# A change to a kernel

A Trainium2 kernel in Tile for eight cores. Each change is traced through the code before it is run; then its result is given, and at the end why.

## The inputs

From the reference program:

~~~python
D_MODEL = 1024
BATCH = 1
SEQ = 256
DEPTH = 2
GRID_W = 64
CTX_LEN = 256
N_MOD = 9
D_FF = 2816
N_BRANCH = 4
BRANCH_WIDTH = D_MODEL // 2
GLA_HEADS = 4
GLA_DV = BRANCH_WIDTH // GLA_HEADS
GLA_DK = GLA_DV // 2
GLA_RANK = 16
GLA_NORMALIZER = 16.0
GLA_CHUNK = 64
SGU_GROUPS = 4
SGU_GC = BRANCH_WIDTH // SGU_GROUPS
SGU_CHUNK = 128
FNET_GROUPS = 4
FNET_GC = BRANCH_WIDTH // FNET_GROUPS
CONV_TAPS = 3
EPS = 1e-6
IN_SIZES = (GLA_HEADS * GLA_DK, GLA_HEADS * GLA_DK, BRANCH_WIDTH, BRANCH_WIDTH, 2 * GLA_RANK,
            BRANCH_WIDTH, BRANCH_WIDTH, BRANCH_WIDTH, BRANCH_WIDTH, BRANCH_WIDTH, BRANCH_WIDTH)
COL_Q = GLA_HEADS * GLA_DK
COL_K = 2 * GLA_HEADS * GLA_DK
COL_V = COL_K + BRANCH_WIDTH
COL_R = COL_V + BRANCH_WIDTH
COL_A = COL_R + 2 * GLA_RANK
IN_WIDTH = COL_A + 6 * BRANCH_WIDTH
kernel_name = 'hybrid_gla_sgu_fnet_conv_dit_block'
_drawn_inputs = setup_float32
def setup_float32(seed: int = 0) -> dict:
    key = jax.random.key(0)
    ks = jax.random.split(key, 22)
    def nrm(k, shape, scale):
        return scale * jax.random.normal(k, shape, jnp.float32)
    return {
        'x': nrm(ks[0], (BATCH, SEQ, D_MODEL), 1.0),
        'c': nrm(ks[1], (BATCH, D_MODEL), 1.0),
        'ctx': nrm(ks[2], (BATCH, CTX_LEN, D_MODEL), 1.0),
        'c_ctx': nrm(ks[3], (D_MODEL,), 1.0),
        'w_ada': nrm(ks[4], (DEPTH, D_MODEL, N_MOD * D_MODEL), 0.5 * D_MODEL ** -0.5),
        'b_ada': nrm(ks[5], (DEPTH, N_MOD * D_MODEL), 0.02),
        'g_norm': 1.0 + nrm(ks[6], (DEPTH, 3, D_MODEL), 0.05),
        'w_ff1': nrm(ks[7], (DEPTH, 2, D_MODEL, D_FF), D_MODEL ** -0.5),
        'w_ff3': nrm(ks[8], (DEPTH, 2, D_MODEL, D_FF), D_MODEL ** -0.5),
        'w_ff2': nrm(ks[9], (DEPTH, 2, D_FF, D_MODEL), D_FF ** -0.5),
        'w_in': nrm(ks[10], (DEPTH, D_MODEL, IN_WIDTH), D_MODEL ** -0.5),
        'w_gla_a2': nrm(ks[11], (DEPTH, 2, GLA_RANK, GLA_HEADS * GLA_DK), GLA_RANK ** -0.5),
        'b_gla_a2': 2.0 + nrm(ks[12], (DEPTH, 2, GLA_HEADS * GLA_DK), 0.1),
        'g_gla_norm': 1.0 + nrm(ks[13], (DEPTH, GLA_HEADS, GLA_DV), 0.05),
        'w_sgu': nrm(ks[14], (DEPTH, SGU_GROUPS, SGU_CHUNK, SGU_CHUNK), 0.5 * SGU_CHUNK ** -0.5),
        'b_sgu': 1.0 + nrm(ks[15], (DEPTH, SGU_GROUPS, SGU_CHUNK), 0.1),
        'w_conv': nrm(ks[16], (DEPTH, CONV_TAPS, BRANCH_WIDTH), CONV_TAPS ** -0.5),
        'w_branch': nrm(ks[17], (DEPTH, N_BRANCH, BRANCH_WIDTH, D_MODEL), BRANCH_WIDTH ** -0.5),
        'w_gate': nrm(ks[18], (DEPTH, N_BRANCH, D_MODEL, D_MODEL), D_MODEL ** -0.5),
        'b_gate': nrm(ks[19], (DEPTH, N_BRANCH, D_MODEL), 0.02),
        'w_out': nrm(ks[20], (DEPTH, D_MODEL, D_MODEL), D_MODEL ** -0.5),
        'g_final': 1.0 + nrm(ks[21], (D_MODEL,), 0.05),
    }
def setup_float32(seed=0):
    import zlib
    import numpy as np
    out = dict(_drawn_inputs(seed))
    spreads = {}
    factors = {'b_gla_a2': 53.184, 'g_gla_norm': 7.203, 'b_gate': 8.0, 'w_gla_a2': 8.0, 'b_sgu': 2.702}
    for name, (base, spread) in spreads.items():
        noise = np.random.default_rng([zlib.crc32(name.encode()), seed]).standard_normal(out[name].shape)
        drawn = base * np.exp(spread * noise) if base else spread * noise
        out[name] = jnp.asarray(drawn.astype(out[name].dtype))
    for name, factor in factors.items():
        out[name] = (out[name] * factor).astype(out[name].dtype)
    return out
def setup_inputs():
    return {k: jnp.asarray(v).astype(jnp.bfloat16) for k, v in setup_float32(0).items()}
~~~

## The kernel

This version passes the check below. Parts that the changes do not touch are left out, as marked.

~~~python
import numpy as np
import ml_dtypes
import concourse.bass as bass
from concourse import mybir
BF = mybir.dt.bfloat16
F32 = mybir.dt.float32
ACT = mybir.ActivationFunctionType
ALU = mybir.AluOpType
# ... lines 9 to 15 stand in the diff
        "x": (None, eight, None),
        "ctx": (None, eight, None),
        "w_ff1": (None, None, None, eight),
        "w_ff3": (None, None, None, eight),
        "w_ff2": (None, None, eight, None),
    }
def _constants():
    P = 128
    t = np.arange(P)
    S, T = t[:, None], t[None, :]
    mf, mb, masks_f, masks_b = [], [], [], []
    for h in LEVELS:
# ... lines 28 to 30 left out
        mf.append(np.where(query, (S >= mid) & (S <= T), (S > T) & (S < mid)))
        mb.append(np.where(~query, (S >= T) & (S < mid), (S >= mid) & (S < T)))
        same = (S // (2 * h)) == (T // (2 * h))
        masks_f.append(same & (S < mid) & (T >= mid))
        masks_b.append(same & (S >= mid) & (T < mid))
    mf.append(S <= T)
    mb.append(S >= T)
# ... lines 38 to 41 left out
    cs = np.concatenate([np.cos(ang), np.sin(ang)], axis=1)
    parts = dict(
        ident=eye,
# ... lines 45 to 50 left out
        mf=np.concatenate(mf, axis=1),
        mb=np.concatenate(mb, axis=1),
        masks=np.concatenate(masks, axis=1),
    )
    offs, cols, o = {}, [], 0
    for k, v in parts.items():
# ... lines 57 to 59 left out
        cols.append(v)
    table = np.concatenate(cols, axis=1).astype(ml_dtypes.bfloat16)
    cl = []
    for half in range(2):
# ... lines 64 to 67 left out
        for f, sg in ((np.cos, 1.0), (np.sin, -1.0)):
            for src in (own, other):
                blocks.append(sg * sc * f(2 * np.pi * np.outer(src, own) / 256))
        cl.append(np.concatenate(blocks, axis=1))
# ... lines 72 to 83 left out
def kernel(tc, ins, outs):
    nc = tc.nc
    V, A, PE, SP, PO = nc.vector, nc.scalar, nc.tensor, nc.sync, nc.gpsimd
    offs, table, cl_np, vec_np = _constants()
    tab_d = nc.inline_tensor(table, name="k_tab")
    cl_d = nc.inline_tensor(cl_np, name="k_cl")
    vec_d = nc.inline_tensor(vec_np, name="k_vec")
    from contextlib import ExitStack
    es = ExitStack()
    with es:
        cpool = es.enter_context(tc.sbuf_pool(name="const", bufs=1))
        wpool = es.enter_context(tc.sbuf_pool(name="wts", bufs=1))
# ... lines 96 to 102 stand in the diff
            with tc.collective(replica_groups=GROUPS, shared_outs=[dst], sems=1, stream=stream) as cc:
                (recv,) = cc.sems
                inc = cc.remote_dma_broadcast_einops(dst, src, remote_sem=recv, repeat="R p f -> S p R f")
                cc.wait_inc(recv, inc, acquire=[dst])
        def alltoall(dst, src, stream):
            with tc.collective(replica_groups=GROUPS, shared_outs=[dst], sems=1, stream=stream) as cc:
                (recv,) = cc.sems
                inc = cc.remote_dma_broadcast_einops(dst, src, remote_sem=recv, rearrange="R p S f -> S p R f")
                cc.wait_inc(recv, inc, acquire=[dst])
        A.preload_act_table_set("natural_log_exp_and_others")
        pid = SP.partition_id()
# ... lines 114 to 121 left out
        def wload(out, in_, n, free=False):
            kk = out.shape[1]
            step = (kk + n - 1) // n
            for i in range(0, kk, step):
# ... lines 126 to 130 left out
                        reason="dma pacing",
                    )
                flow.append(ins_)
        tab = cpool.tile([128, table.shape[1]], BF, name="tab")
        early = offs["cs"][0]
        A.dma_start(out=tab[:, :early], in_=tab_d[:, :early])
        def C(k):
            a, b = offs[k]
            return tab[:, a:b]
        crow = cpool.tile([16, 128], BF, name="crow")
        SP.dma_start(out=crow[0:8, :], in_=ins["c"][0, :].rearrange("(k p) -> k p", p=128))
# ... lines 142 to 148 stand in the diff
        wada[0, 0] = wpool.tile([128, 8, 256], BF, name="wada00", tag="wada0")
        SP.dma_start(
            out=wada[0, 0][:],
            in_=ins["w_ada"][0, :, bass.ds(pid * 256, 256)].rearrange("(k p) c -> p k c", p=128),
        )
        vra = cpool.tile([128, 128], BF, name="vra")
        A.dma_start(out=vra[0:72, :], in_=ins["b_ada"][0].rearrange("(r p) -> r p", p=128))
        A.dma_start(out=vra[72:120, :], in_=ins["g_norm"].rearrange("l n (k p) -> (l n k) p", p=128))
        vrb = cpool.tile([128, 128], BF, name="vrb")
        A.dma_start(out=vrb[0:72, :], in_=ins["b_ada"][1].rearrange("(r p) -> r p", p=128))
        A.dma_start(out=vrb[72:80, :], in_=ins["g_final"].rearrange("(k p) -> k p", p=128))
        ffw = {}
        def load_ffn(l, j):
            a = wpool.tile([128, 8, 352], BF, name="w1", tag="w1", bufs=2)
            b = wpool.tile([128, 8, 352], BF, name="w3", tag="w3", bufs=2)
            c = wpool.tile([128, 3, 1024], BF, name="w2", tag="w2", bufs=2)
# ... lines 165 to 175 left out
        vec = cpool.tile([128, 6], F32, name="vec")
        SP.dma_start(out=vec[:], in_=vec_d[bass.ds(half, 1)].rearrange("o p c -> (o p) c"))
        cl = cpool.tile([128, 4, 128], BF, name="cl")
# ... lines 179 to 192 left out
        def load_mixer(l):
# ... lines 194 to 206 left out
            d["wa2"] = cpool.tile([128, 128], BF, name=f"wa2_{l}")
            PO.memset(d["wa2"][:], 0.0)
            d["ba2"] = cpool.tile([1, 2, 64], BF, name=f"ba2_{l}")
# ... lines 210 to 216 left out
            d["ws"] = cpool.tile([128, 128], BF, name=f"ws_{l}")
            SP.dma_start(out=d["ws"][:], in_=ins["w_sgu"][l, bass.ds(grp, 1)].rearrange("o i j -> (o i) j"))
            d["bs"] = cpool.tile([1, 128], BF, name=f"bs_{l}")
# ... lines 220 to 236 left out
        for s in range(2):
            pt = ps([128, 8, 32], BF)
            for k in range(8):
                PE.transpose(pt[:, k, :], xrow[s][:, k * 128 : (k + 1) * 128], C("ident")[0:32, 0:32])
            t = cpool.tile([128, 8, 32], F32, name=f"sT{s}")
            V.tensor_copy(t[:], pt[:])
            sT.append(t)
        epsc = cpool.tile([128, 1], F32, name="epsc")
        V.memset(epsc[:], EPS)
        def sig_into(o, x, scale=-1.0, bias=0.0):
            A.activation(o, x, ACT.Exp, scale=scale, bias=bias)
            A.activation(o, o, ACT.Ln, bias=1.0)
            A.activation(o, o, ACT.Exp, scale=-1.0)
        def rsqrt(y, x):
            A.activation(y, x, ACT.Ln, bias=epsc[:])
            A.activation(y, y, ACT.Exp, scale=-0.5)
        pt = ps([128, 16], BF)
# ... lines 254 to 270 stand in the diff
            t = cpool.tile([128, rows], F32, name=nm)
            V.tensor_copy(t[:], p[:, 0:rows])
            return t
# ... lines 274 to 300 stand in the diff
                bias.unsqueeze(2).to_broadcast([128, 8 * ntile, 2]), ALU.add,
            )
            mods[l, part] = m
        def mod_scale(l, n, sc):
            a = cpool.tile([128, 8, 2], F32, name=f"A{l}{n}")
            V.scalar_tensor_tensor(
                a[:], sc, 1.0, hold["gnorm"][:, l, n, :].unsqueeze(2).to_broadcast([128, 8, 2]), ALU.add, ALU.mult
            )
            return a
        def mod_first(l):
            m = mods[l, 0]
            mod[l, 0] = [mod_scale(l, 0, m[:, 8:16, :]), m[:, 0:8, :], None]
        def mod_rest(l):
            m = mods[l, 1]
            g0 = cpool.tile([128, 8, 2], F32, name=f"G{l}0")
            V.tensor_scalar(g0[:], m[:, 0:8, :], 0.5, None, ALU.mult)
            mod[l, 0][2] = g0
            mod[l, 1] = [mod_scale(l, 1, m[:, 16:24, :]), m[:, 8:16, :], m[:, 24:32, :]]
            g2 = cpool.tile([128, 8, 2], F32, name=f"G{l}2")
            V.tensor_scalar(g2[:], m[:, 48:56, :], 0.5, None, ALU.mult)
# ... lines 321 to 324 left out
        def spawn(prio, gen, at=0.0):
            tasks.append([prio, len(tasks), gen, at, None])
        def run():
            now = 0.0
            while tasks:
                def ready(t):
                    if t[4] is not None:
# ... lines 332 to 334 left out
                cand = [(r, t) for r, t in cand if r is not None]
# ... lines 336 to 356 left out
        clock = [0.0]
        def signal(ev, lat=0.0):
            events[ev] = clock[0] + lat
        U = 0.12
        def rms(s):
            sq = apool.tile([128, 8, 32], BF, name="sq", tag=f"sq{s}")
            A.activation(sq[:], sT[s][:], ACT.Square)
            pm = ps([128, 32])
            for k in range(8):
                PE.matmul(pm[:], C("onesd"), sq[:, k, :], start=(k == 0), stop=(k == 7))
# ... lines 367 to 393 stand in the diff
                    dt = 2 * b + d
                    for k in range(nk):
                        PE.matmul(p[:, d, :], lhs(k, dt), mov(k), start=(k == 0), stop=(k == nk - 1))
                for d in range(2):
                    dt = 2 * b + d
                    o = snd[:, :, dt, :]
                    i = p[:, d, :].rearrange("p (s t) -> p s t", t=32)
                    g = G[:, dt, s : s + 1]
                    if d == 0:
                        V.tensor_scalar(o, i, g, None, ALU.mult)
                    else:
                        A.activation(o, i, ACT.Copy, scale=g)
                if b < 3:
                    yield (2 * nk * U, 0)
            if done:
                signal(done)
            rcv = xpool.tile([128, 8, 8, 32], BF, name="yrcv", tag=f"rcv{s}", bufs=2)
            alltoall(rcv[:].rearrange("p r d t -> p r (d t)"), snd[:].rearrange("p r d t -> p r (d t)"), s)
            yield (2 * nk * U, 3.6)
            p = ps([128, 8, 32])
            for r in range(8):
                PE.matmul(p[:], C("ident"), rcv[:, r], start=(r == 0), stop=(r == 7))
            V.tensor_tensor(sT[s][:], sT[s][:], p[:], ALU.add)
            yield (8 * U, 1.1)
        def t_ffn(s, l, j, n, done=None):
# ... lines 419 to 439 stand in the diff
                lambda k: gT[0 : kw[k], k, :], done,
            )
        def transp(dst, src, rows=128):
            PE.transpose(dst, src, C("ident")[0:rows, 0:rows])
        def t_gla_prep(s, l, natural, g):
            d = mxw[l]
            pa = ps([128, 256])
            o = pa[:].rearrange("p (r t) -> p r t", t=32)
            for k in range(8):
                q = k % 4
                PE.matmul(
                    o[32 * q : 32 * q + 32], d["wa"][:, k, :], hT[s][:, :, k, :],
                    start=(k < 4), stop=(k >= 4), skip_group_check=True,
                )
            if natural:
# ... lines 455 to 468 stand in the diff
                V.tensor_copy(kT[64:128, 0, :], pqk[64:128, order[0]])
                V.tensor_scalar(qT[0:64, :], pqk[0:64, order[0]], 0.125, None, ALU.mult)
                V.tensor_scalar(qT[64:128, :], pqk[0:64, order[0]], 0.125, None, ALU.mult)
            yield (8 * U, 0)
            pl = ps([128, 2, 128])
            for o in range(2):
                PE.matmul(pl[:, o, :], aT[:, o, :], d["wa2"][:], start=True, stop=False)
# ... lines 476 to 489 stand in the diff
            V.tensor_tensor(gl[:].rearrange("p o r c -> p (o r c)"), gg[:], ghf, ALU.subtract)
# ... lines 491 to 501 stand in the diff
                        for r, nm in enumerate(("mf", "mb")):
                            mv = C(nm)[:, b * 512 : (b + 1) * 512]
                            PE.matmul(
                                pe[64 * r : 64 * r + 64, :], src[:, 0, r, :], mv, start=st, stop=not st,
                                skip_group_check=True,
                            )
                    A.activation(
                        E[:, 4 * b : 4 * b + 4, :].rearrange("p l t -> p (l t)"), pe[:], ACT.Exp, scale=1.0 / 16
                    )
                g["E"] = E
            pk = ps([128, 2, 2, 64])
            for r, mk in enumerate(("mkf", "mkb")):
                PE.matmul(pk[:, :, r, :], C(mk), gh[:, :, r, :], start=True, stop=False)
                PE.matmul(pk[:, :, r, :], C(mk), gl[:, :, r, :], start=False, stop=True)
            pt = ps([128, 2])
# ... lines 517 to 527 stand in the diff
            yield (0.4 if natural else 1.6, 2.0)
        def final_state(l, kv_own, kv_oth, tot, ci):
            tt = apool.tile([128, 2], F32, name="tt", tag="tt")
            V.tensor_tensor(tt[:, 0:1], tot[:, 1:2], vec[:, ci + 1 : ci + 2], ALU.mult)
            V.tensor_tensor(tt[:, 1:2], tot[:, 0:1], vec[:, ci : ci + 1], ALU.mult)
            te = apool.tile([128, 2], F32, name="te", tag="te")
            A.activation(te[:], tt[:], ACT.Exp, scale=1.0 / 16)
            s1 = apool.tile([128, 128], F32, name="s1", tag="s1")
            V.tensor_scalar(s1[:], kv_own, te[:, 0:1], None, ALU.mult)
            s0 = cpool.tile([128, 128], F32, name=f"s0_{l}")
            V.scalar_tensor_tensor(s0[:], kv_oth, te[:, 1:2], s1[:], ALU.mult, ALU.add)
            hold["s0", l] = s0
            signal(f"state{l}", 1.5)
        def t_ctx_state(l):
            d = mxw[l]
            g = {}
            pvf = ps([128, 256])
            proj(pvf[:], lambda k: d["wv"][:, k, :], 1)
            vf = apool.tile([128, 2, 128], BF, name="vf", tag="vf")
            A.copy(vf[:].rearrange("p o t -> p (o t)"), pvf[:])
            yield (8 * U, 0)
# ... lines 549 to 551 left out
            pv = ps([128, 2, 128], BF)
            for o in range(2):
                transp(pv[:, o, :], vf[:, o, :])
            vt = apool.tile([128, 2, 128], BF, name="vt", tag="vt1")
            A.copy(vt[:], pv[:])
            yield (0.15, 0)
            yield from prep
            pkv = ps([128, 2, 128])
            for o in range(2):
                PE.matmul(pkv[:, o, :], g["kh"][:, o].rearrange("p r c -> p (r c)"), vt[:, o, :], start=True, stop=True)
            final_state(l, pkv[:, 0, :], pkv[:, 1, :], g["tot"], 4)
# ... lines 563 to 569 stand in the diff
                A.copy(snd[:, b, 0, :], p[:])
                V.tensor_copy(snd[:, b, 1, 0:128], p[:, 128:256])
                V.tensor_copy(snd[:, b, 1, 128:256], p[:, 0:128])
                if b < 3:
                    yield (8 * U, 0)
            rcv = xpool.tile([128, 8, 2, 128], BF, name="prcv", tag=f"rcv{s}", bufs=2)
            alltoall(
                rcv[:].rearrange("p r o t -> p r (o t)"), snd[:].rearrange("p g h t -> p (g h) t"), s
            )
            x["rcv"] = rcv
            signal(x["ev"] + "p", 3.8 + 8 * U)
            yield (8 * U, 0)
        def t_gates(s, l, x):
# ... lines 583 to 585 left out
            for b in range(2):
                for ct in range(2):
                    p = ps([128, 256])
                    proj(p[:], lambda k: d["wg"][:, b, k, ct * 128 : (ct + 1) * 128], s)
                    i = 4 * l + 2 * b + ct
                    e = apool.tile([128, 256], F32, name="ge", tag="ge", bufs=2)
                    A.activation(e[:], p[:], ACT.Exp, bias=hold["bg"][:, i : i + 1], scale=-1.0)
                    A.activation(e[:], e[:], ACT.Ln, bias=1.0)
                    A.activation(th[:, b, ct, :], e[:], ACT.Exp, scale=-1.0)
                    yield (8 * U, 0)
            signal(x["ev"] + "g")
        def t_gla(s, l, x):
            br = x["br"]
# ... lines 599 to 609 stand in the diff
                for r in range(2):
                    n = 8 if r == 0 else 7
                    lo = 64 * r
                    pS = ps([128, 4, 128])
                    w = min(4, n - 4 * b)
                    for i in range(w):
                        lv = 4 * b + i
                        if lv < 7:
                            PE.matmul(pS[:, i, :], K[lo : lo + 64, lv, :], Q[lo : lo + 64, lv, :], start=True, stop=True)
                        else:
                            PE.matmul(pS[:, i, :], kT[0:64, 0, :], qT[0:64, :], start=True, stop=True)
                    a = 8 * r + 4 * b
                    V.tensor_tensor(MA[:, a : a + w, :], pS[:, 0:w, :], masks[:, a : a + w, :], ALU.mult)
            yield (0.5, 0)
            yield x["ev"] + "p"
            rcv = x["rcv"]
            pv = ps([128, 2, 128], BF)
            for o in range(2):
# ... lines 628 to 656 stand in the diff
                yield (0.0, 1.5)
            po = ps([128, 128])
# ... lines 659 to 670 stand in the diff
            transp(pT[:], on[:])
            V.scalar_tensor_tensor(br[:, 0, :], pT[:], hold["ggla"][:, l : l + 1], sr[:], ALU.mult, ALU.mult)
            yield (0.1, 0)
            signal(x["ev"] + "o", 0.4)
        def t_rest(s, l, x):
            d = mxw[l]
            br = x["br"]
            yield x["ev"] + "p"
# ... lines 679 to 709 stand in the diff
                    zp[:, 0, 0:1], rcv[:, 6, 1, 127:128], vec[:, 2:3], rcv[:, 7, 1, 127:128], ALU.mult, ALU.mult
                )
                V.scalar_tensor_tensor(
                    zp[:, 0, 129:130], rcv[:, 6, 1, 0:1], vec[:, 3:4], rcv[:, 7, 1, 0:1], ALU.mult, ALU.mult
                )
                taps = [zp[:, :, i : i + 128] for i in range(3)]
                shp = [128, 1, 128]
            y = apool.tile(shp, F32, name="cy", tag=f"cy{s}")
            V.tensor_scalar(y[:], taps[0], cw[:, 3 * l : 3 * l + 1], None, ALU.mult)
            for i in (1, 2):
                V.scalar_tensor_tensor(y[:], taps[i], cw[:, 3 * l + i : 3 * l + i + 1], y[:], ALU.mult, ALU.add)
            V.tensor_tensor(r2(br[:, 3, :]), y[:], r2(rcv[:, 5, 0, :]), ALU.mult)
            yield (0.35, 1.5)
            pf = ps([128, 128])
            i = 0
            for f in range(2):
                for o in range(2):
                    PE.matmul(
                        pf[:], xc[:, o, f * 128 : (f + 1) * 128], cl[:, 2 * f + o, :], start=(i == 0), stop=(i == 3)
                    )
                    i += 1
            A.copy(br[:, 2, :], pf[:])
            yield (0.25, 0.8)
            pS = ps([128, 128])
            PE.matmul(pS[:], z[:], d["wsT"][:], start=True, stop=False)
            PE.matmul(pS[:], C("ones")[0:1, :], d["bs"][:], start=False, stop=True)
            V.tensor_tensor(br[:, 1, :], rcv[:, 2, 0, :], pS[:], ALU.mult)
            yield (0.15, 0)
            signal(x["ev"] + "r", 0.4)
        def t_back(s, l, x, done):
            d = mxw[l]
# ... lines 741 to 747 stand in the diff
                )
            rcv = xpool.tile([128, 8, 2, 128], BF, name="brcv", tag=f"rcv{s}", bufs=2)
            alltoall(
                rcv[:].rearrange("p r b t -> p r (b t)"), snd[:].rearrange("p b q t -> p (b q) t"), s
            )
            yield (0.0, 4.2)
            yield x["ev"] + "g"
            th = x["th"]
            m = apool.tile([128, 2, 256], BF, name="m", tag=f"m{s}")
            for ct in range(2):
                tm = []
                for b in range(2):
                    p = ps([128, 2, 128])
                    for g in range(4):
                        PE.matmul(
                            p[:], d["wbr"][:, b, g, ct * 128 : (ct + 1) * 128], rcv[:, 2 * g : 2 * g + 2, b, :],
# ... lines 764 to 766 left out
                    V.tensor_tensor(t[:], th[:, b, ct, :], p[:].rearrange("p h t -> p (h t)"), ALU.mult)
                    tm.append(t)
                V.tensor_tensor(m[:, ct, :], tm[0][:], tm[1][:], ALU.add)
                yield (8 * U, 1.0 if ct else 0.0)
            yield from t_tail(
# ... lines 772 to 775 left out
        def t_mixer(s, l, pr, done):
# ... lines 777 to 780 left out
            yield from t_front(s, l, x)
            yield pr[2]
            yield from t_back(s, l, x, done)
        def mixer_consts(l):
            d = mxw[l]
            p = ps([128, 128], BF)
            transp(p[:], d["ws"][:])
            d["wsT"] = cpool.tile([128, 128], BF, name=f"wsT{l}")
            V.tensor_copy(d["wsT"][:], p[:])
        def setup_b():
            vtb = vec_t(vrb, 96, "vtb")
            hold["vtb"] = vtb
            hold["gfin"] = vtb[:, 72:80]
            bg = cpool.tile([128, 8], F32, name="bg")
            V.tensor_scalar(bg[:], vtb[:, 80:88], -1.0, None, ALU.mult)
# ... lines 796 to 826 stand in the diff
            load_ffn(0, 1)
            wada[1, 0] = wpool.tile([128, 8, 256], BF, name="wada10", tag="wada0")
            wada[1, 1] = wpool.tile([128, 8, 896], BF, name="wada11", tag="wada")
            wload(wada[1, 0][:], ins["w_ada"][1, :, bass.ds(pid * 256, 256)].rearrange("(k p) c -> p k c", p=128), 2)
            wload(
                wada[1, 1][:], ins["w_ada"][1, :, bass.ds(pid * 896 + 2048, 896)].rearrange("(k p) c -> p k c", p=128), 4
            )
            load_ffn(1, 0)
            signal("wada1", 22.0)
            yield "wada1"
            yield from t_ada1()
            yield "x00_0"
            yield "x00_1"
            load_mixer(1)
            signal("mx1")
            yield "f01_0"
            yield "f01_1"
# ... lines 844 to 851 stand in the diff
            yield "ffw01"
            yield from t_ffn(0, 0, 1, 2, "f01_0")
            yield "ada1"
            yield from t_norm(0, 1, 0)
            yield from t_ffn(0, 1, 0, 0)
            yield from t_norm(0, 1, 1)
            yield "mx1"
            mixer_consts(1)
            yield from t_mixer(0, 1, (1, 6, 1), "x10_0")
            yield from t_norm(0, 1, 2)
# ... lines 862 to 869 stand in the diff
            yield from t_norm(1, 0, 2)
            yield "ffw01"
            yield from t_ffn(1, 0, 1, 2, "f01_1")
            yield "ada1"
            yield from t_norm(1, 1, 0)
            yield from t_ffn(1, 1, 0, 0)
# ... lines 876 to 881 stand in the diff
        spawn(2, t_ada0(), 3.0)
        spawn(4, t_load_ada1())
        run()
        rstd = rms(0)
        xa = apool.tile([128, 8, 32], F32, name="xa", tag="xa0")
        V.tensor_tensor(xa[:], sT[0][:], hold["gfin"].unsqueeze(2).to_broadcast([128, 8, 32]), ALU.mult)
        xo = apool.tile([128, 8, 32], BF, name="xo", tag="xo")
        V.tensor_tensor(xo[:], xa[:], rstd, ALU.mult)
        pf = ps([32, 8, 128], BF)
        for k in range(8):
# ... lines 892 to 897 left out
~~~

## The check

Each version is built for the chip and then run in the instruction-level simulator with its race detector on. The run must end, and the outputs must be finite and agree with the reference within bounds. A version can fail by a data race, a semaphore race, a deadlock, NaN or inf, wrong values, a read of memory that it has not written, or a refusal by the build. The simulator fills memory that was never written with NaN and refuses most reads of bytes that still belong to an earlier tile. Tile gives a tile its slot at its first write; tiles of one tag take their slots in the order in which the code first writes them, while other ready work may be reordered; a deadlock over slots is found when the kernel is built. The race detector takes semaphore waits and drains, with what follows from them, as order. Queue order serves between TensorE's matmuls and transposes, except in the row-tile case below; on another engine it does not order a compute instruction's write after an earlier compute instruction's read, whatever the distance. It also counts as data races, when nothing orders them, two engines on one PSUM bank and 32-partition quadrant, reads included; two matmuls from different row tiles of one tiling mode into one bank and quadrant; and two Pool instructions in which different Q7 cores both read or both write the same 16 partitions, the cores being counted from each operand's start partition. A wait on an engine's compute instruction covers its earlier compute instructions. Most reads of SBUF or PSUM bytes last written under another tensor's name are refused, padding included.

## Change 1, to the kernel above

~~~diff
--- before.py
+++ after.py
@@ -9,7 +9,6 @@
 GROUPS = [list(range(8))]
 EPS = 1e-6
 LEVELS = (64, 32, 16, 8, 4, 2, 1)
-DBG = None
 def input_shard_spec():
     eight = ("core_a", "core_b", "hbm")
     return {
@@ -96,7 +95,7 @@
         apool = es.enter_context(tc.sbuf_pool(name="acts", bufs=1))
         xpool = es.enter_context(tc.sbuf_pool(name="xch", bufs=1))
         ppool = es.enter_context(tc.psum_pool(name="ps", bufs=8))
-        es.enter_context(tc.manual_schedule(engines={mybir.EngineType.PE}))
+        es.enter_context(tc.manual_schedule(engines={mybir.EngineType.PE, mybir.EngineType.Activation, mybir.EngineType.DVE}))
         def ps(shape, dt=F32):
             return ppool.tile(shape, dt, name="ps", tag="ps")
         def allgather(dst, src, stream):
@@ -142,7 +141,7 @@
         A.dma_start(out=crow[8:16, :], in_=ins["c_ctx"].rearrange("(k p) -> k p", p=128))
         xrow = []
         for s, nm in enumerate(("x", "ctx")):
-            t = xpool.tile([32, 1024], BF, name="xrow", tag=f"snd{s}", bufs=2)
+            t = xpool.tile([32, 1024], BF, name="xrow", tag=f"snd{s}")
             A.dma_start(out=t[:], in_=ins[nm][0])
             xrow.append(t)
         wada = {}
@@ -254,17 +253,11 @@
         PE.transpose(pt[:], crow[:], C("ident")[0:16, 0:16])
         csg = cpool.tile([128, 16], F32, name="csg")
         sig_into(csg[:], pt[:])
-        csp = cpool.tile([128, 8, 32], BF, name="csp")
-        V.memset(csp[:], 0.0)
+        csp = cpool.tile([128, 8, 2], BF, name="csp")
         V.tensor_tensor(
-            csp[:, :, 0:2].rearrange("p k s -> p s k"),
+            csp[:].rearrange("p k s -> p s k"),
             csg[:].rearrange("p (s k) -> p s k", s=2), pt[:].rearrange("p (s k) -> p s k", s=2), ALU.mult,
         )
-        sel = cpool.tile([128, 2], F32, name="sel")
-        for s in range(2):
-            V.tensor_reduce(
-                sel[:, s : s + 1], C("ident")[:, s:128:32], axis=mybir.AxisListType.X, op=ALU.add
-            )
         def vec_t(src, rows, nm):
             p = ps([128, 128], BF)
             PE.transpose(p[:, 0:rows], src[0:rows, :], C("ident")[0:rows, 0:rows])
@@ -274,27 +267,18 @@
         hold, mod, hT, mods = {}, {}, {}, {}
         def adaln_mm(l, part, ntile):
             w = wada[l, part]
-            n = ntile * 128
-            row = apool.tile([128, n], F32, name="mrow", tag="mrow")
-            for c0 in range(0, n, 512):
-                cw = min(512, n - c0)
-                p = ps([128, 512])
-                for k in range(8):
-                    q = k % 4
-                    PE.matmul(
-                        p[32 * q : 32 * q + 32, 0:cw], csp[:, k, :], w[:, k, c0 : c0 + cw],
-                        start=(k < 4), stop=(k >= 4), skip_group_check=True,
-                    )
-                V.tensor_copy(row[:, c0 : c0 + cw], p[:, 0:cw])
-            return row
-        def adaln_out(l, part, ntile, row, bias):
             pt = ps([128, ntile, 2])
             for t in range(ntile):
-                PE.matmul(pt[:, t, :], row[:, t * 128 : (t + 1) * 128], sel[:], start=True, stop=True)
+                for k in range(8):
+                    PE.matmul(
+                        pt[:, t, :], w[:, k, t * 128 : (t + 1) * 128], csp[:, k, :], start=(k == 0), stop=(k == 7)
+                    )
             snd = cpool.tile([128, ntile * 2], F32, name=f"msnd{l}{part}")
             V.tensor_copy(snd[:], pt[:].rearrange("p t s -> p (t s)"))
             rcv = cpool.tile([128, 8, ntile * 2], F32, name=f"mrcv{l}{part}")
             allgather(rcv[:], snd[:], "m")
+            return rcv
+        def adaln_out(l, part, ntile, rcv, bias):
             m = cpool.tile([128, 8 * ntile, 2], F32, name=f"mod{l}{part}")
             V.tensor_tensor(
                 m[:], rcv[:].rearrange("p r (t s) -> p (r t) s", s=2),
@@ -367,27 +351,27 @@
             rstd = apool.tile([128, 32], F32, name="rstd", tag=f"rstd{s}")
             rsqrt(rstd[:], pm[:])
             return rstd[:].unsqueeze(1).to_broadcast([128, 8, 32])
-        def norm_gather(s, l, n):
+        def norm_gather(s, l, n, rstd=None):
             sc, sh = mod[l, n][0], mod[l, n][1]
-            rstd = rms(s)
+            rstd = rms(s) if rstd is None else rstd
             xa = apool.tile([128, 8, 32], F32, name="xa", tag=f"xa{s}")
             V.tensor_tensor(xa[:], sT[s][:], bcast(sc[:], s), ALU.mult)
             x2 = apool.tile([128, 8, 32], F32, name="x2", tag=f"x2{s}")
             V.tensor_tensor(x2[:], xa[:], rstd, ALU.mult)
             h = apool.tile([128, 8, 32], BF, name="hs", tag=f"hs{s}")
             V.tensor_tensor(h[:], x2[:], bcast(sh, s), ALU.add)
-            t = xpool.tile([128, 8, 8, 32], BF, name="hT", tag=f"hT{s}", bufs=2)
+            t = xpool.tile([128, 8, 8, 32], BF, name="hT", tag=f"hT{s}")
             allgather(t[:].rearrange("p r k t -> p r (k t)"), h[:].rearrange("p k t -> p (k t)"), s)
             hT[s] = t
         def proj(out, w, s):
             o = out.rearrange("p (r t) -> p r t", t=32)
             for k in range(8):
                 PE.matmul(o, w(k), hT[s][:, :, k, :], start=(k == 0), stop=(k == 7))
-        def t_norm(s, l, n):
-            norm_gather(s, l, n)
+        def t_norm(s, l, n, rstd=None):
+            norm_gather(s, l, n, rstd)
             yield (0.25, 5.2)
         def t_tail(s, G, nk, lhs, mov, done=None):
-            snd = xpool.tile([128, 8, 8, 32], BF, name="ysnd", tag=f"snd{s}", bufs=2)
+            snd = xpool.tile([128, 8, 8, 32], BF, name="ysnd", tag=f"snd{s}")
             for b in range(4):
                 p = ps([128, 2, 256])
                 for d in range(2):
@@ -419,21 +403,21 @@
             w1, w3, w2 = ffw[l, j]
             gT = apool.tile([128, 3, 256], BF, name="gT", tag=f"gT{s}")
             sp = ((0, 128), (128, 128), (256, 96))
-            sas = []
-            for m, (m0, mw) in enumerate(sp):
-                pa = ps([128, 256])
-                proj(pa[0:mw], lambda k: w1[:, k, m0 : m0 + mw], s)
-                sa = apool.tile([128, 256], F32, name="sa", tag="sa", bufs=4)
-                sig_into(sa[0:mw], pa[0:mw])
-                V.tensor_tensor(sa[0:mw], sa[0:mw], pa[0:mw], ALU.mult)
-                sas.append(sa)
-                yield (8 * U, 0)
-            for m, (m0, mw) in enumerate(sp):
-                pb = ps([128, 256])
-                proj(pb[0:mw], lambda k: w3[:, k, m0 : m0 + mw], s)
-                V.tensor_tensor(gT[0:mw, m, :], sas[m][0:mw], pb[0:mw], ALU.mult)
-                yield (8 * U, 0.4 if m == 2 else 0)
+            sas = {}
+            for w, m in ((0, 0), (0, 1), (1, 0), (0, 2), (1, 1), (1, 2)):
+                m0, mw = sp[m]
+                p = ps([128, 256])
+                proj(p[0:mw], lambda k: (w1, w3)[w][:, k, m0 : m0 + mw], s)
+                if w == 0:
+                    sa = sas[m] = apool.tile([128, 256], F32, name="sa", tag=f"sa{s}", bufs=2)
+                    sig_into(sa[0:mw], p[0:mw])
+                    V.tensor_tensor(sa[0:mw], sa[0:mw], p[0:mw], ALU.mult)
+                else:
+                    V.tensor_tensor(gT[0:mw, m, :], sas[m][0:mw], p[0:mw], ALU.mult)
+                yield (8 * U, 0.4 if (w, m) == (1, 2) else 0)
             kw = (128, 128, 96)
+            if (l, j) == (0, 0):
+                yield "ada0"
             yield from t_tail(
                 s, mod[l, n][2], 3,
                 lambda k, dt: w2[0 : kw[k], k, dt * 128 : (dt + 1) * 128],
@@ -455,14 +439,14 @@
                 order = [slice(0, 128), slice(128, 256)]
             else:
                 order = [bass.ds(vhalf * 128, 128), bass.ds((1 - vhalf) * 128, 128)]
-            aT = apool.tile([128, 2, 128], BF, name="aT", tag="aT")
+            aT = apool.tile([128, 2, 128], BF, name="aT", tag=f"aT{s}")
             for o in range(2):
                 V.tensor_copy(aT[:, o, :], pa[:, order[o]])
             yield (3 * U, 0)
             pqk = ps([128, 256])
             proj(pqk[:], lambda k: d["wqk"][:, k, :], s)
-            kT = apool.tile([128, 2, 128], BF, name="kT", tag="kT")
-            qT = apool.tile([128, 128], BF, name="qT", tag="qT")
+            kT = apool.tile([128, 2, 128], BF, name="kT", tag=f"kT{s}")
+            qT = apool.tile([128, 128], BF, name="qT", tag=f"qT{s}")
             for o in range(2):
                 V.tensor_copy(kT[0:64, o, :], pqk[64:128, order[o]])
             if not natural:
@@ -476,14 +460,14 @@
                 PE.matmul(
                     pl[:, o, :], C("ones")[0:1, :], d["ba2"][:].rearrange("o r c -> o (r c)"), start=False, stop=True
                 )
-            ab = apool.tile([128, 256], F32, name="ab", tag="ab")
+            ab = apool.tile([128, 256], F32, name="ab", tag=f"ab{s}")
             plf = pl[:].rearrange("p o c -> p (o c)")
             A.activation(ab[:], plf, ACT.Abs)
             A.activation(ab[:], ab[:], ACT.Exp, scale=-1.0)
             A.activation(ab[:], ab[:], ACT.Ln, bias=1.0)
-            gg = apool.tile([128, 256], F32, name="gg", tag="gg")
-            gh = apool.tile([128, 2, 2, 64], BF, name="gh", tag="gh")
-            gl = apool.tile([128, 2, 2, 64], BF, name="gl", tag="gl")
+            gg = apool.tile([128, 256], F32, name="gg", tag=f"gg{s}")
+            gh = apool.tile([128, 2, 2, 64], BF, name="gh", tag=f"gh{s}")
+            gl = apool.tile([128, 2, 2, 64], BF, name="gl", tag=f"gl{s}")
             ghf = gh[:].rearrange("p o r c -> p (o r c)")
             V.scalar_tensor_tensor(ghf, plf, 0.0, ab[:], ALU.min, ALU.subtract)
             V.scalar_tensor_tensor(gg[:], plf, 0.0, ab[:], ALU.min, ALU.subtract)
@@ -491,11 +475,11 @@
             pkt = ps([128, 2, 64], BF)
             for o in range(2):
                 transp(pkt[:, o, :], kT[0:64, o, :], 64)
-            kt = apool.tile([128, 2, 64], BF, name="kt", tag="kt")
+            kt = apool.tile([128, 2, 64], BF, name="kt", tag=f"kt{s}")
             V.tensor_copy(kt[:], pkt[:])
             yield (0.4, 3.2)
             if not natural:
-                E = apool.tile([128, 8, 128], BF, name="E", tag="E")
+                E = apool.tile([128, 8, 128], BF, name="E", tag=f"E{s}")
                 for b in range(2):
                     pe = ps([128, 512])
                     for src, st in ((gh, True), (gl, False)):
@@ -517,11 +501,11 @@
             for o in range(2):
                 PE.matmul(pt[:, o : o + 1], gh[:, o].rearrange("p r c -> p (r c)"), C("ones")[:, 0:1], start=True, stop=False)
                 PE.matmul(pt[:, o : o + 1], gl[:, o].rearrange("p r c -> p (r c)"), C("ones")[:, 0:1], start=False, stop=True)
-            ek = apool.tile([128, 2, 2, 64], BF, name="ek", tag="ek")
+            ek = apool.tile([128, 2, 2, 64], BF, name="ek", tag=f"ek{s}")
             A.activation(ek[:], pk[:], ACT.Exp, scale=1.0 / 16)
-            tot = apool.tile([128, 2], F32, name="tot", tag="tot")
+            tot = apool.tile([128, 2], F32, name="tot", tag=f"tot{s}")
             V.tensor_copy(tot[:], pt[:])
-            kh = apool.tile([128, 2, 2, 64], BF, name="kh", tag="kh")
+            kh = apool.tile([128, 2, 2, 64], BF, name="kh", tag=f"kh{s}")
             for r in range(2):
                 V.tensor_tensor(kh[:, :, r, :], ek[:, :, r, :], kt[:], ALU.mult)
             g.update(kh=kh, tot=tot, kT=kT, qT=qT)
@@ -563,7 +547,7 @@
             yield (0.15, 0)
         def t_front(s, l, x):
             d = mxw[l]
-            snd = xpool.tile([128, 4, 2, 256], BF, name="psnd", tag=f"snd{s}", bufs=2)
+            snd = xpool.tile([128, 4, 2, 256], BF, name="psnd", tag=f"snd{s}")
             for b in range(4):
                 p = ps([128, 256])
                 proj(p[:], lambda k: d["wty"][:, k, b * 128 : (b + 1) * 128], s)
@@ -599,11 +583,11 @@
             g = {}
             yield from t_gla_prep(s, l, False, g)
             E, kh, tot, kT, qT = (g[k] for k in ("E", "kh", "tot", "kT", "qT"))
-            Q = apool.tile([128, 8, 128], BF, name="Q", tag="Q")
-            K = apool.tile([128, 7, 128], BF, name="K", tag="K")
+            Q = apool.tile([128, 8, 128], BF, name="Q", tag=f"Q{s}")
+            K = apool.tile([128, 7, 128], BF, name="K", tag=f"K{s}")
             V.tensor_tensor(Q[:], E[:], qT[:].unsqueeze(1).to_broadcast([128, 8, 128]), ALU.mult)
             V.tensor_tensor(K[:], E[:, 0:7, :], kT[:, 0:1, :].to_broadcast([128, 7, 128]), ALU.mult)
-            MA = apool.tile([128, 15, 128], BF, name="MA", tag="MA")
+            MA = apool.tile([128, 15, 128], BF, name="MA", tag=f"MA{s}")
             masks = C("masks").rearrange("p (b t) -> p b t", t=128)
             yield (0.0, 0.8)
             for b in range(2):
@@ -628,29 +612,29 @@
                 transp(pv[:, o, :], rcv[:, 0, o, :])
             vt = apool.tile([128, 2, 128], BF, name="vt", tag=f"vt{s}")
             A.copy(vt[:], pv[:])
-            rt = apool.tile([128, 128], F32, name="rt", tag="rt")
+            rt = apool.tile([128, 128], F32, name="rt", tag=f"rt{s}")
             sig_into(rt[:], rcv[:, 1, 0, :])
-            sr = apool.tile([128, 128], F32, name="sr", tag="sr")
+            sr = apool.tile([128, 128], F32, name="sr", tag=f"sr{s}")
             V.tensor_tensor(sr[:], rt[:], rcv[:, 1, 0, :], ALU.mult)
             yield (0.15, 0.5)
             pkv = ps([128, 2, 128])
             for o in range(2):
                 if o == 1 or s == 1:
                     PE.matmul(pkv[:, o, :], kh[:, o].rearrange("p r c -> p (r c)"), vt[:, o, :], start=True, stop=True)
-            Si = apool.tile([128, 128], BF, name="Si", tag="Si")
+            Si = apool.tile([128, 128], BF, name="Si", tag=f"Si{s}")
             if s == 1:
                 V.tensor_scalar(Si[:], pkv[:, 1, :], vec[:, 0:1], None, ALU.mult)
                 final_state(l, pkv[:, 0, :], pkv[:, 1, :], tot, 0)
                 yield (0.15, 2.0)
             else:
-                kvo = apool.tile([128, 128], F32, name="kvo", tag="kvo")
+                kvo = apool.tile([128, 128], F32, name="kvo", tag=f"kvo{s}")
                 V.tensor_copy(kvo[:], pkv[:, 1, :])
-                te = apool.tile([128, 1], F32, name="tex", tag="tex")
+                te = apool.tile([128, 1], F32, name="tex", tag=f"tex{s}")
                 A.activation(te[:], tot[:, 1:2], ACT.Exp, scale=1.0 / 16)
                 yield (0.1, 0)
                 yield f"state{l}"
                 s0 = hold["s0", l]
-                t1 = apool.tile([128, 128], F32, name="sm1", tag="sm1")
+                t1 = apool.tile([128, 128], F32, name="sm1", tag=f"sm1{s}")
                 V.scalar_tensor_tensor(t1[:], s0[:], te[:], kvo[:], ALU.mult, ALU.add)
                 V.tensor_tensor(t1[:], t1[:], s0[:], ALU.subtract)
                 V.scalar_tensor_tensor(Si[:], t1[:], vec[:, 0:1], s0[:], ALU.mult, ALU.add)
@@ -659,12 +643,12 @@
             for b in range(15):
                 PE.matmul(po[:], MA[:, b, :], vt[:, 0, :], start=(b == 0), stop=False)
             PE.matmul(po[:], Q[:, 7, :], Si[:], start=False, stop=True)
-            ss = apool.tile([128, 1], F32, name="oss", tag="oss")
-            sq = apool.tile([128, 128], F32, name="osq", tag="osq")
+            ss = apool.tile([128, 1], F32, name="oss", tag=f"oss{s}")
+            sq = apool.tile([128, 128], F32, name="osq", tag=f"osq{s}")
             A.activation(sq[:], po[:], ACT.Square, scale=128.0 ** -0.5, accum_out=ss[:])
-            rs = apool.tile([128, 1], F32, name="ors", tag="ors")
+            rs = apool.tile([128, 1], F32, name="ors", tag=f"ors{s}")
             rsqrt(rs[:], ss[:])
-            on = apool.tile([128, 128], BF, name="on", tag="on")
+            on = apool.tile([128, 128], BF, name="on", tag=f"on{s}")
             V.tensor_scalar(on[:], po[:], rs[:], None, ALU.mult)
             yield (1.0, 1.8)
             pT = ps([128, 128], BF)
@@ -679,31 +663,31 @@
             rcv = x["rcv"]
             pz = ps([128, 128], BF)
             transp(pz[:], rcv[:, 3, 0, :])
-            zr = apool.tile([128, 128], F32, name="zr", tag="zr")
+            zr = apool.tile([128, 128], F32, name="zr", tag=f"zr{s}")
             A.copy(zr[:], pz[:])
-            st = apool.tile([128, 6], F32, name="bst", tag="bst")
+            st = apool.tile([128, 6], F32, name="bst", tag=f"bst{s}")
             V.bn_stats(st[:], zr[:])
-            ag = apool.tile([128, 2], F32, name="bag", tag="bag")
+            ag = apool.tile([128, 2], F32, name="bag", tag=f"bag{s}")
             V.bn_aggr(ag[:], st[:])
-            rv = apool.tile([128, 1], F32, name="brv", tag="brv")
+            rv = apool.tile([128, 1], F32, name="brv", tag=f"brv{s}")
             rsqrt(rv[:], ag[:, 1:2])
-            z = apool.tile([128, 128], BF, name="z", tag="z")
+            z = apool.tile([128, 128], BF, name="z", tag=f"z{s}")
             V.tensor_scalar(z[:], zr[:], ag[:, 0:1], rv[:], ALU.subtract, ALU.mult)
             px = ps([128, 2, 256])
             for o in range(2):
                 PE.matmul(px[:, o, :], rcv[:, 4, o, :], C("cs"), start=True, stop=True)
-            xc = apool.tile([128, 2, 256], BF, name="xc", tag="xc")
+            xc = apool.tile([128, 2, 256], BF, name="xc", tag=f"xc{s}")
             A.copy(xc[:], px[:])
             cw = hold["wconv"]
             if s == 0:
-                zp = apool.tile([128, 2, 66], BF, name="zp0", tag="zp0")
+                zp = apool.tile([128, 2, 66], BF, name="zp0", tag=f"zp0{s}")
                 PO.memset(zp[:], 0.0)
                 r2 = lambda a: a.rearrange("p (r t) -> p r t", r=2)
                 V.tensor_tensor(zp[:, :, 1:65], r2(rcv[:, 6, 0, :]), r2(rcv[:, 7, 0, :]), ALU.mult)
                 taps = [zp[:, :, i : i + 64] for i in range(3)]
                 shp = [128, 2, 64]
             else:
-                zp = apool.tile([128, 1, 130], BF, name="zp1", tag="zp1")
+                zp = apool.tile([128, 1, 130], BF, name="zp1", tag=f"zp1{s}")
                 r2 = lambda a: a.unsqueeze(1)
                 V.tensor_tensor(zp[:, :, 1:129], r2(rcv[:, 6, 0, :]), r2(rcv[:, 7, 0, :]), ALU.mult)
                 V.scalar_tensor_tensor(
@@ -741,7 +725,7 @@
             br = x["br"]
             yield x["ev"] + "r"
             yield x["ev"] + "o"
-            snd = xpool.tile([128, 2, 4, 256], BF, name="bsnd", tag=f"snd{s}", bufs=2)
+            snd = xpool.tile([128, 2, 4, 256], BF, name="bsnd", tag=f"snd{s}")
             for b in (1, 0):
                 V.tensor_copy(
                     snd[:, b], br[:, 2 * b : 2 * b + 2, :].rearrange("p b t -> p (b t)").unsqueeze(1).to_broadcast([128, 4, 256])
@@ -796,31 +780,28 @@
             hold["bg"] = bg
             hold["wconv"] = vtb[:, 88:94]
             hold["ggla"] = vtb[:, 94:96]
-        row0 = adaln_mm(0, 0, 2)
+        rcv0 = adaln_mm(0, 0, 2)
         vta = vec_t(vra, 120, "vta")
         hold["gnorm"] = vta[:, 72:120].rearrange("p (l n k) -> p l n k", l=2, n=3)
-        adaln_out(0, 0, 2, row0, vta[:, 0:16])
-        mod_first(0)
         load_mixer(0)
         def t_ada0():
             r = adaln_mm(0, 1, 7)
-            yield (1.0, 0.8)
+            setup_b()
+            yield (3.0, 3.0)
             adaln_out(0, 1, 7, r, vta[:, 16:72])
             mod_rest(0)
-            setup_b()
-            yield (0.3, 0)
+            signal("ada0")
         def t_ada1():
             vtb = hold["vtb"]
             r = adaln_mm(1, 0, 2)
-            yield (0.4, 0.8)
+            yield (0.8, 3.0)
             adaln_out(1, 0, 2, r, vtb[:, 0:16])
             mod_first(1)
             r = adaln_mm(1, 1, 7)
-            yield (1.0, 0.8)
+            yield (3.0, 3.0)
             adaln_out(1, 1, 7, r, vtb[:, 16:72])
             mod_rest(1)
-            yield (0.2, 0)
-            signal("ada1", 3.0)
+            signal("ada1")
         def t_load_ada1():
             yield "f00_0"
             yield "f00_1"
@@ -844,8 +825,9 @@
             load_ffn(1, 1)
             signal("ff11")
         def t_x():
-            yield from t_norm(0, 0, 0)
+            yield from t_norm(0, 0, 0, rstd0[0])
             yield from t_ffn(0, 0, 0, 0, "f00_0")
+            yield "ada0"
             yield from t_norm(0, 0, 1)
             yield from t_mixer(0, 0, (2, 5, 1), "x00_0")
             yield from t_norm(0, 0, 2)
@@ -862,8 +844,9 @@
             yield "ff11"
             yield from t_ffn(0, 1, 1, 2)
         def t_c():
-            yield from t_norm(1, 0, 0)
+            yield from t_norm(1, 0, 0, rstd0[1])
             yield from t_ffn(1, 0, 0, 0, "f00_1")
+            yield "ada0"
             yield from t_norm(1, 0, 1)
             mixer_consts(0)
             yield from t_mixer(1, 0, (0, 6, 3), "x00_1")
@@ -876,6 +859,9 @@
             yield from t_norm(1, 1, 1)
             yield "mx1"
             yield from t_ctx_state(1)
+        rstd0 = [rms(0), rms(1)]
+        adaln_out(0, 0, 2, rcv0, vta[:, 0:16])
+        mod_first(0)
         signal("ffw01")
         spawn(1, t_x())
         spawn(0, t_c())
~~~

### Trace

1. The hunks in order.
 - `DBG` goes.
 - `manual_schedule` also covers Activation and DVE.
 - `xrow` (tag `snd{s}`) drops to one slot.
 - `csp` shrinks from [128,8,32] with a memset to [128,8,2]; `sel` goes.
 - `adaln_mm` now makes `pt[:, t, :]` directly and does the allgather; `adaln_out` only adds the bias; tag `mrow` goes.
 - `norm_gather`/`t_norm` accept an `rstd`; `hT{s}` and every `snd{s}` drop to one slot.
 - `t_ffn` interleaves w1 and w3 pieces, with `sa{s}` at two slots, and waits for `ada0` when (l, j) is (0, 0).
 - The tags of `t_gla_prep`, `t_gla` and `t_rest` gain `{s}`.
 - `setup_b` moves ahead of `adaln_out(0, 1, ...)`; `ada0` is a new event; `rms(0)`, `rms(1)` and `adaln_out(0,0)` move to just before `run()`.

2. Fixed order on three engines. Can an instruction wait on one later in code? Data dependencies point backwards in code, so only slots can point forwards: a tile whose tag is rewritten before the earlier holder's last access has been emitted. Every tag alive across a yield therefore needs a check, because tasks for s=0 and s=1 interleave there. Steps 3 to 6 do this for the tags that the diff changes.

3. `sa{s}`, two slots. The pairs are (0,0), (0,1), (1,0), (0,2), (1,1), (1,2).
 - (0,0) takes slot 0 and (0,1) slot 1.
 - (1,0) reads `sas[0]`, its last use.
 - (0,2) takes slot 0 again; the reader stands earlier in code.
 - (1,1) reads slot 1 and (1,2) reads slot 0.
 
 No forward wait. The lambda's `w`, `m0`, `mw` are used inside `proj` at once, so late binding does no harm. `gT[0:mw, m, :]` is written for m=0,1,2 before `t_tail` reads `gT[0 : kw[k], k, :]` with kw 128, 128, 96. Closed.

4. GLA and rest tags. `E`, `Q`, `K`, `MA`, `kh`, `tot`, `kT`, `qT`, `kt` live over yields, and now carry `{s}`. Can one s have two holders? `t_back` yields on `x["ev"] + "r"` and `"o"`, signalled at the ends of `t_rest` and `t_gla`, so a later mixer of that s follows both. `t_ctx_state(1)` uses s=1 and comes after `t_mixer(1, 0, ...)` inside `t_c`. Unsuffixed `tt`, `te`, `s1` in `final_state` have no yield between write and last read, and `ge` stays within one iteration. Do new names collide? `zp00` and `zp11` are distinct; `vt1` in `t_ctx_state` equals `vt{s}` for s=1, but those users are sequential, as just shown. `kt0` and `kT0` differ in case. Closed.

5. `snd{s}` with one slot. For s=0: `xrow` is last read by the `PE.transpose` into `pt[:, k, :]`, before any task. Then `ysnd`, `psnd`, `bsnd`, `ysnd` follow in one chain, and each one's `alltoall` is emitted before the next one's first write. Each is fully written: in `psnd` `[:, b, 0, :]` and two halves of `[:, b, 1]` for four b; in `bsnd` both b. Nothing of an older tile is read. The wait is longer with one slot, but it points backwards. Closed.

6. `hT{s}` with one slot. The next allgather writes peers' bytes too, so a peer must have finished `proj` on the old tile. The collective names `shared_outs=[dst]`, and the slot's release depends on the old readers. Are all readers emitted earlier? `t_gates` reads `hT[s]`, and `t_back` yields on `"g"` before `t_tail`; `t_gla_prep` is covered by `"o"`; the next `t_norm` follows `t_back`. `t_ctx_state(1)` is the last reader for s=1. Could cores wait in a ring? All cores run the same code in the same order, and a peer's release needs only instructions that stand before that collective. No cycle appears on the printed lines. Which engine carries the ready signals is not printed.

7. `adaln_mm` arithmetic. The stationary operand is `w[:, k, t*128:(t+1)*128]`, [128,128], the moving one is `csp[:, k, :]`, [128,2], so the output is [128,2] per t: W transposed times c. The old path computed c transposed times W in four quadrants and summed and transposed them with `sel`; the same numbers, in the same (t, s) layout that `"p r (t s) -> p (r t) s"` reads. For ntile=7: 56 matmuls into 14 columns. For t=0, k=0 has start and k=7 stop; then t=1 starts. The Trainium skill's PSUM page says a starting matmul clears the bits of the whole bank, not the data. Group t=0 is complete by then, and column 1 accumulates on its own bits. At t=6 nothing differs. Every stationary operand here spans all 128 partitions, so no row-tile conflict. Closed.

8. `csp` without a memset: the write covers 2 values of s by 8 of k, all 16 columns, and every read stays within them. `pt` is the only PSUM input of that DVE op, and the output is SBUF. Legal.

9. Moved reads. `mod[0, 0][2]` is None until `mod_rest(0)`. `t_ffn` yields `"ada0"` before evaluating `mod[l, n][2]` in the `t_tail` call, and `signal("ada0")` follows `mod_rest(0)`. `mod[0, 1]` is read in `t_norm(·,0,1)`, after another `yield "ada0"`. `mod[0, 0][0]` and `[1]` come from `mod_first(0)`, before `run()`. `hold["bg"]`, `ggla`, `wconv`, `vtb` come from `setup_b`, emitted before the signal; the mixers follow it. `t_ada1` needs `f00_0`, which itself follows `ada0`. `t_ada0` waits for no event, so no event ring.

10. `rstd0`. Tags `rstd0` and `rstd1` have one slot each. `rms(0)` and `rms(1)` write them before `run()`; the first norm of each s reads its own, and the next `rms(s)` is in the second norm of that s. `rcv0` is a constant-pool tile named `mrcv00`, written by its allgather and read once. Closed.

11. `mixer_consts(0)` runs in `t_c`, but `t_x` also uses `wsT` in `t_rest`. Both wait on `ada0`; `t_c` calls it right after its norm, while `t_x` must first pass its norm, four `t_front` trips and the `"p"` event with its 3.8 latency. The picking lines are left out; the order looks safe by a wide margin.

12. PSUM slots. Each `ps` tile is read out before the task's next yield (`pa`, `pl`, `pkt`, `pkv`, `po`, `p` in `t_tail`), so few of eight are alive at once. Two engines reading one bank, as `t_tail` does with `p[:, 0]` and `p[:, 1]`, are ordered by bank tracking, not by the choice of schedule.

13. Space per partition. Added for the second s: aT, kT 1024; qT 256; ab, gg 2048; gh, gl 1024; kt 256; E 2048; ek, kh 1024; Q 2048; K 1792; MA 3840; rt, sr 1024; Si 256; osq 512; on 256; zr 512; z 256; xc 1024: 19200 bytes, plus six tiny tiles. Freed: `snd` 8192, `hT` 8192, `mrow` 3584, `csp` 480: 20448. `sa` stays at 4096. Even at 128 bytes for each tiny tile the total does not grow.

14. Weighing. The riskiest new access is the remote write into the single `hT{s}` slot; it closes because `yield x["ev"] + "g"` and `"o"` put every reader before the next `t_norm`. Next comes slot order under fixed ACT and DVE order, closed by the `{s}` tags. What remains is left-out lines (DMA pacing, task picking). The forecast is that the version passes.

Verdict before the run: it passes the check (chance of passing: 82 in 100).

### Result

The version passed the check.

## Why change 1 passed

A near version deadlocked:

~~~text
concourse.bass_interp.DeadlockException: Deadlock detected!
Tile sa_1780 (needed by I-1781, InstActivation from kernel.py::246) is waiting for a slot of tag 'sa' (without tag= or offset=, a tile's tag is its name) of pool 'acts' (bufs=4); all of that tag's slots are held by sa_1713, sa_1727, sa_1752, sa_1766.
Tile w3_1930 (needed by I-1934, InstDMACopy from kernel.py::125) is waiting for a slot of tag 'w3' (without tag= or offset=, a tile's tag is its name) of pool 'wts' (bufs=2); all of that tag's slots are held by w3_626, w3_644.
If the tiles on a line above must be live at the same time, raise bufs= for their tag or give some of them another tag.
[cut]
~~~

From that version to this one:

~~~diff
--- before.py
+++ after.py
@@ -404,18 +404,16 @@
             gT = apool.tile([128, 3, 256], BF, name="gT", tag=f"gT{s}")
             sp = ((0, 128), (128, 128), (256, 96))
-            sas = []
-            for m, (m0, mw) in enumerate(sp):
-                pa = ps([128, 256])
-                proj(pa[0:mw], lambda k: w1[:, k, m0 : m0 + mw], s)
-                sa = apool.tile([128, 256], F32, name="sa", tag="sa", bufs=4)
-                sig_into(sa[0:mw], pa[0:mw])
-                V.tensor_tensor(sa[0:mw], sa[0:mw], pa[0:mw], ALU.mult)
-                sas.append(sa)
-                yield (8 * U, 0)
-            for m, (m0, mw) in enumerate(sp):
-                pb = ps([128, 256])
-                proj(pb[0:mw], lambda k: w3[:, k, m0 : m0 + mw], s)
-                V.tensor_tensor(gT[0:mw, m, :], sas[m][0:mw], pb[0:mw], ALU.mult)
-                yield (8 * U, 0.4 if m == 2 else 0)
+            sas = {}
+            for w, m in ((0, 0), (0, 1), (1, 0), (0, 2), (1, 1), (1, 2)):
+                m0, mw = sp[m]
+                p = ps([128, 256])
+                proj(p[0:mw], lambda k: (w1, w3)[w][:, k, m0 : m0 + mw], s)
+                if w == 0:
+                    sa = sas[m] = apool.tile([128, 256], F32, name="sa", tag=f"sa{s}", bufs=2)
+                    sig_into(sa[0:mw], p[0:mw])
+                    V.tensor_tensor(sa[0:mw], sa[0:mw], p[0:mw], ALU.mult)
+                else:
+                    V.tensor_tensor(gT[0:mw, m, :], sas[m][0:mw], p[0:mw], ALU.mult)
+                yield (8 * U, 0.4 if (w, m) == (1, 2) else 0)
             kw = (128, 128, 96)
             if (l, j) == (0, 0):
~~~

The order on ScalarE, VectorE and TensorE is now the order of the code, so a tile slot must never have to be freed by an instruction that stands, on one of these engines, behind the blocked write or behind work that depends on it. The place nearest to breaking was `sa`, which lives across yields while the two FFN tasks interleave.

The near version kept one tag, `tag="sa", bufs=4`, for both streams and wrote three `sa` tiles per stream before the first w3 product. Two tasks can then need six tiles from four slots. Its message shows that state: `sa_1780`, needed by an InstActivation, waits while `sa_1713`, `sa_1727`, `sa_1752` and `sa_1766` hold all four. Their freeing multiplies, `sas[m][0:mw]`, stand later on VectorE than the blocked tile's own `V.tensor_tensor(sa[0:mw], sa[0:mw], pa[0:mw], ALU.mult)`; in code order they cannot pass it. The waiting `w3_1930` is likely a consequence.

Here the tag is `f"sa{s}"` with `bufs=2`, and the order is `((0, 0), (0, 1), (1, 0), (0, 2), (1, 1), (1, 2))`. The (1,0) multiply releases the first tile before (0,2) writes the third, so each stream holds at most two and the other stream cannot take them. The rule, that an emission-ordered engine cannot overtake a slot wait, comes from the code's `manual_schedule` line and the message.

On a chip. No chip run of this version is shown, and a pass in the simulator leaves that open.

The trace in hindsight. The forecast was right. Step 3 decided it: two slots per stream, and the reader of each slot stands before its next writer. Step 2 named the general risk correctly.

Step 12's claim, "Each `ps` tile is read out before the task's next yield", holds wherever the code is printed: `pa`, `pqk` and `pl` in `t_gla_prep`, and `pvf`, `pv` and `pkv` in `t_ctx_state`, are all read before the yield that follows. Only left-out lines stay unchecked.

Step 13 recounts to 19200 added and 20448 freed. Step 6 left the ready signals' engine open and step 11 guessed at task picking; the pass answers neither, and shows only that neither did harm in this build in the simulator.

To carry over. When engines are switched to code order, check each tile tag that lives across a yield: count the tiles all interleaved tasks can hold before the first release stands in the code.
